# A change to a kernel

A Trainium2 kernel in raw Bass. Each change is traced through the code before it is run; then its result is given, and at the end why.

## The inputs

From the reference program:

~~~python
D_MODEL = 1024
BATCH = 1
SEQ = 512
DEPTH = 2
N_EVEN = (DEPTH + 1) // 2
N_ODD = DEPTH // 2
CHUNK = 64
EPS = 1e-6
RET_HEADS = 4
RET_DV = D_MODEL // 2 // RET_HEADS
RET_DK = RET_DV
ROPE_BASE = 10000.0
GLA_HEADS = 4
GLA_DV = D_MODEL // 2 // GLA_HEADS
GLA_DK = GLA_DV // 2
GLA_RANK = 16
GLA_TAU = 16.0
AB_SIZES = (RET_HEADS * RET_DK, RET_HEADS * RET_DK, RET_HEADS * RET_DV, RET_HEADS * RET_DV,
            GLA_HEADS * GLA_DK, GLA_HEADS * GLA_DK, GLA_HEADS * GLA_DV, GLA_HEADS * GLA_DV,
            GLA_RANK)
AB_IN = sum(AB_SIZES)
HGRN_DK = 128
HGRN_HEADS = D_MODEL // HGRN_DK
HGRN_DV = D_MODEL // HGRN_HEADS
C_IN = 4 * D_MODEL
D_FF = ((8 * D_MODEL // 3 + 255) // 256) * 256
N_EXPERTS = 8
TOP_K = 2
EXPERT_FF = 7 * D_MODEL // 2
OUT_SCALE = (2 * DEPTH) ** -0.5
DEPTH_2 = 1
N_HEADS_A = 8
HEAD_DIM_A = 64
ROPE_DIM_A = HEAD_DIM_A // 4
NOPE_DIM_A = HEAD_DIM_A - ROPE_DIM_A
KV_RANK = 128
IDX_HEADS = 8
IDX_DIM = 32
IDX_ROPE_DIM = IDX_DIM // 4
def setup_inputs(seed=0):
    out = dict(first_inputs(seed))
    for name, value in second_inputs(seed + 1).items():
        if name != "x":
            out[name + "_2"] = value
    return out
def setup_inputs(seed=0):
    import zlib
    import numpy as np
    out = dict(_drawn_inputs(seed))
    spreads = {}
    factors = {'gla_b_a2': 3.263,
     'ret_norm_g': 5.399,
     'gla_norm_g': 6.493,
     'hgrn_lb_logits': 6.296,
     'hgrn_norm_g': 4.775,
     'g_mix_2': 3.223,
     'g_kv_2': 7.817,
     'g_out_a_2': 8.0,
     'g_out_b_2': 8.0,
     'g_ffn_2': 5.864}
    for name, (base, spread) in spreads.items():
        noise = np.random.default_rng([zlib.crc32(name.encode()), seed]).standard_normal(out[name].shape)
        drawn = base * np.exp(spread * noise) if base else spread * noise
        out[name] = jnp.asarray(drawn.astype(out[name].dtype))
    for name, factor in factors.items():
        out[name] = (out[name] * factor).astype(out[name].dtype)
    return out
~~~

## The kernel

This version passes the check below. Parts that the changes do not touch are left out, as marked.

~~~python
from contextlib import ExitStack
import itertools
import concourse.bass as bass
from concourse import mybir
F32 = mybir.dt.float32
BF16 = mybir.dt.bfloat16
I32 = mybir.dt.int32
U32 = mybir.dt.uint32
ALU = mybir.AluOpType
ACT = mybir.ActivationFunctionType
AX = mybir.AxisListType
P = 128
T = 512
TT = T // P
D = 1024
KD = D // P
# ... lines 17 to 42 left out
    at, out = 0, {}
# ... lines 44 to 52 left out
        at, w = where[name]
# ... lines 54 to 99 left out
        self.sem = stack.enter_context(nc.semaphore(name))
# ... lines 101 to 104 left out
    def at(self, n):
        return n + self.base
# ... lines 107 to 120 left out
class Stages:
# ... lines 122 to 127 left out
    def sig(self, name, pool_dma=False):
        if name not in self.signals:
            self.signals[name] = Signal(self.nc, self.stack, name, True) if pool_dma else self.spare.pop()
        return self.signals[name]
# ... lines 132 to 134 left out
    def const(self, name):
        at, w = self.where[name]
        return self.consts[:, at:at + w]
# ... lines 138 to 142 left out
    def up(self):
        self.n += 1
        return 1
    def value(self):
        return self.base + self.n
def norm_stage(S, name, gain, shift=None, xn_dram=None, ahead=None, xn=None):
    nc, h, xT, ps = S.nc, S.h, S.xT, S.ps
    with ExitStack() as st:
# ... lines 151 to 153 left out
        squares, inverse, roots, normed, normed_a, turned, own, stored = (
            S.sig(x) for x in ("n_squares", "n_inverse", "n_roots", "n_normed", "n_normed_a", "n_turned", "n_own", "n_stored"))
        ident = S.const("ident")
        with nc.Block(name) as block:
# ... lines 158 to 169 left out
            def _(dve):
                o = Count(own)
                dve.wait_ge(squares.sem, squares.at(TT))
                nc.vector.tensor_scalar(ss[:, :], ss[:, :], 1.0 / D, EPS, ALU.mult, ALU.add).then_inc(own.sem, o.up())
# ... lines 174 to 220 left out
def load_chunk(S, sp, ring, c, w):
    loaded, at = S.sig(f"p_loaded{c % NW}"), 0
    for part in pieces(w):
        n = part.shape[1]
        sp.dma_start(ring[:, c % NW, :, at:at + n], part.rearrange("(k p) n -> p k n", p=P)).then_inc(loaded.sem, 16)
# ... lines 226 to 234 left out
        self.after = next(self.steps, None)
    def to(self, group, most=100):
# ... lines 237 to 242 left out
def project_stage(S, name, chunks, wring, sides=()):
    nc, xT, ps = S.nc, S.xT, S.ps
# ... lines 245 to 263 left out
    with ExitStack() as st:
# ... lines 265 to 267 left out
        summed = S.sig("p_summed")
# ... lines 269 to 274 left out
        def at(c, m):
            return next(i for i, g in enumerate(groups) if g[0] == c and g[1] == m)
# ... lines 277 to 280 left out
        with nc.Block(name) as block:
            @block.sync
            def _(sp):
                for c in range(NW, len(chunks)):
                    sp.wait_ge(summed.sem, summed.at(ends[c - NW]))
                    load_chunk(S, sp, wring, c, chunks[c][0])
            @block.tensor
            def _(pe):
                more = Beside([b.pe(pe) for b in beside])
                for i, g in enumerate(groups):
# ... lines 291 to 306 left out
                    last.then_inc(summed.sem, 1)
                    more.to(i - 2, 2)
                more.rest()
            def evacuate(eng, me):
                more = Beside([(b.act if me == "act" else b.dve)(eng) for b in beside])
                more.to(-1)
                for i, g in enumerate(groups):
# ... lines 314 to 318 left out
                    eng.wait_ge(summed.sem, summed.at(i + 1))
# ... lines 320 to 353 left out
class Angles:
    def __init__(self, S, pos_i, scratch, freqs, tables):
        self.S, self.pos_i, self.scratch, self.freqs, self.tables = S, pos_i, scratch, freqs, tables
        self.got, self.own, self.ready, self.sines = S.sig("a_got"), S.sig("a_own"), S.sig("a_ready"), S.sig("a_sines")
        self.steps = 0
    def load(self, sp, positions):
        sp.dma_start(self.pos_i, positions.partition_broadcast(P)).then_inc(self.got.sem, 16)
# ... lines 361 to 364 left out
    def dve(self, dve):
        nc, own = self.S.nc, self.own
# ... lines 367 to 372 left out
        for f, (cos, sin) in zip(self.freqs, self.tables):
# ... lines 374 to 379 left out
            for part in (TWO_PI_HI, TWO_PI_MID, TWO_PI_LO):
                nc.vector.scalar_tensor_tensor(sin, turns, -part, sin, ALU.mult, ALU.add).then_inc(own.sem, o.up())
# ... lines 382 to 386 left out
    def act(self, act):
        nc = self.S.nc
        yield -1
        for n, (cos, sin) in enumerate(self.tables):
            act.wait_ge(self.ready.sem, self.ready.at(n + 1))
            half_pi = self.S.const("freq")[:, 3:4]
            nc.scalar.activation(cos, cos, ACT.Sin, bias=half_pi, scale=-1.0).then_inc(self.sines.sem, 1)
# ... lines 394 to 401 left out
        self.S, self.angles, self.scratch, self.tiles = S, angles, scratch, tiles
        self.swapped, self.own = S.sig("r_swapped"), S.sig("r_own")
    def __call__(self, at, ready):
        self.at, self.ready = at, ready
        return self
    def pe(self, pe):
        nc, ps = self.S.nc, self.S.ps
# ... lines 409 to 415 left out
        nc, ps, own = self.S.nc, self.S.ps, self.own
# ... lines 417 to 431 left out
def retention_stage(S, q, k, v, mix):
    nc, ps = S.nc, S.ps
    NH = 4
    scored, decayed, summed, taken = S.sig("t_scored"), S.sig("t_decayed"), S.sig("t_summed"), S.sig("t_taken")
    decay = S.const("decay").rearrange("p (h t) -> p h t", h=NH)
    with ExitStack() as st:
        probs = S.sb("ret_probs", [P, 2, TT, T], F32, st)
        with nc.Block("retention") as block:
            @block.tensor
            def _(pe):
# ... lines 442 to 447 left out
                def outputs(h):
# ... lines 449 to 456 left out
                    last.then_inc(summed.sem, 1)
# ... lines 458 to 463 left out
            def _(dve):
                for h in range(NH):
                    if h >= 2:
                        dve.wait_ge(summed.sem, summed.at(h - 1))
# ... lines 468 to 473 left out
            def _(act):
                for h in range(NH):
                    act.wait_ge(summed.sem, summed.at(h + 1))
# ... lines 477 to 482 left out
class LogGate:
    def __init__(self, S, y, e, tiles, factor, group):
        self.S, self.y, self.e, self.tiles, self.factor, self.group = S, y, e, tiles, factor, group
        self.made, self.own, self.logs, self.low, self.out = (S.sig("g_" + x) for x in ("made", "own", "logs", "low", "out"))
        self.n_act = 0
    def __call__(self, at, ready):
        self.at, self.ready = at, ready
        return self
    def pe(self, pe):
        nc, ps = self.S.nc, self.S.ps
        for n, (lhsT, rhs, bias, dst) in enumerate(self.tiles):
# ... lines 494 to 499 left out
    def act(self, act):
        nc, ps, own = self.S.nc, self.S.ps, self.own
        o = Count(own)
        for n, (lhsT, rhs, bias, dst) in enumerate(self.tiles):
# ... lines 504 to 507 left out
            nc.scalar.activation(y, ps[7][0:r, :], ACT.Identity, bias=bias).then_inc(self.low.sem, 1)
# ... lines 509 to 513 left out
            nc.scalar.activation(e, e, ACT.Ln, bias=1.0).then_inc(self.logs.sem, 1)
# ... lines 515 to 517 left out
        for n, (lhsT, rhs, bias, dst) in enumerate(self.tiles):
# ... lines 519 to 532 left out
def gated_stage(S, name, n_packs, heads, q, k, logf, v, mix, head0):
    nc, ps = S.nc, S.ps
# ... lines 535 to 538 left out
    sig = S.sig
# ... lines 540 to 543 left out
    turned, turned_sb, updates, states, outs, taken = (
        sig(x) for x in ("q_turned", "q_turned_sb", "q_updates", "q_states", "q_outs", "q_taken"))
    restart = S.const("restart")
    masks = S.const("levels").bitcast(U32).rearrange("p (l i) -> p l i", l=L + 1)
    ident = S.const("ident")
    with ExitStack() as st:
# ... lines 550 to 566 left out
        with nc.Block(name) as block:
            @block.vector
            def _(dve):
# ... lines 570 to 573 left out
                def differ(p, l):
# ... lines 575 to 580 left out
                    nc.vector.tensor_tensor(dv, gv, gv[:, :, at:at + 1].broadcast_to([P, T // (2 * b), 2 * b]),
# ... lines 582 to 589 left out
                def pick(p, s):
# ... lines 591 to 596 left out
                    for hd in range(heads):
                        ins = nc.vector.copy_predicated(
                            sT[:, p % 2, hd, :, :], masks[:, l:l + 1, :].broadcast_to([P, TT, P]),
# ... lines 600 to 685 left out
            def _(pe):
                def score(p, s):
# ... lines 688 to 696 left out
                    for hd in range(heads):
                        r = slice(hd * W, (hd + 1) * W)
                        for c in range(TT):
                            cc = slice(c * P, (c + 1) * P)
                            last = nc.tensor.matmul(bank(p, s, hd)[:, cc], kx[r, cc], qx[r, cc], start=True, stop=True)
                    last.then_inc(scored.sem, 1)
                def turn(p):
# ... lines 704 to 706 left out
                    for c in range(TT):
                        last = nc.tensor.transpose(ps[4][:, c * P:(c + 1) * P], kd[:, c * P:(c + 1) * P], ident)
# ... lines 709 to 719 left out
                def bring_out(p):
# ... lines 721 to 726 left out
                    for hd in range(heads):
                        r = slice(hd * W, (hd + 1) * W)
                        for c in range(TT):
                            cc = slice(c * P, (c + 1) * P)
# ... lines 731 to 751 left out
def head_norm_stage(S, name, mix, width, gain_row, gate, ahead):
    nc, ps, xT = S.nc, S.ps, S.xT
    NH = D // width
    squares, own, inverse, roots, ready, gained, turned, taken, got = (
        S.sig("m_" + x) for x in ("squares", "own", "inverse", "roots", "ready", "gained", "turned", "taken", "got"))
    n_own = 0
    with ExitStack() as st:
        sq = S.sb(name + "_sq", [P, 2, D], F32, st)
        gains = S.sb(name + "_gains", [P, D], F32, st)
        ss = S.sb(name + "_ss", [P, TT, NH], F32, st)
        r = S.sb(name + "_r", [P, TT, NH], F32, st)
        with nc.Block(name) as block:
            @block.sync
            def _(sp):
                for at, src in gain_row:
                    n = src.shape[0]
                    sp.dma_start(gains[:, at:at + n], src.partition_broadcast(P)).then_inc(got.sem, 16)
# ... lines 769 to 791 left out
            def _(dve):
                nonlocal n_own
# ... lines 794 to 803 left out
                for t in range(TT):
                    m = mix[:, t, :].rearrange("p (h w) -> p h w", h=NH)
                    nc.vector.tensor_tensor(m, m, r[:, t, :].unsqueeze(2).broadcast_to([P, NH, width]), ALU.mult).then_inc(own.sem, o.up())
# ... lines 807 to 814 left out
                n_own = o.n
            @block.tensor
            def _(pe):
                for t in range(TT):
                    pe.wait_ge(ready.sem, ready.at(t + 1))
                    for half in range(2):
                        for kk in range(4):
                            c = 4 * half + kk
                            last = nc.tensor.transpose(ps[2 * t + half][:, kk * P:(kk + 1) * P],
                                                       mix[:, t, c * P:(c + 1) * P], S.const("ident"))
                        last.then_inc(turned.sem, 1)
        for s, n in ((squares, TT), (own, n_own), (inverse, 1), (roots, 1), (ready, TT), (turned, 8), (taken, 8),
# ... lines 827 to 830 left out
def swiglu_stage(S, name, letter, rows, hidden, units, weights, x_of, gather, emit):
    nc, ps = S.nc, S.ps
# ... lines 833 to 836 left out
    sig = lambda x: S.sig(letter + x)
# ... lines 838 to 841 left out
    y_ready, y_taken, y_turned, emitted, zeros_ready = (
        sig(x) for x in ("y_ready", "y_taken", "y_turned", "emitted", "zeros"))
    with ExitStack() as st:
        wg = S.sb(name + "_wg", [P, 2, KD, GROUP], F32, st)
        wu = S.sb(name + "_wu", [P, 2, KD, GROUP], F32, st)
        wd = S.sb(name + "_wd", [P, 2, 2, D], F32, st)
# ... lines 848 to 857 left out
        with nc.Block(name) as block:
# ... lines 859 to 873 left out
            def _(pe):
                pe.wait_ge(zeros_ready.sem, zeros_ready.at(1))
                with pe.Fori(0, units(pe)) as u:
# ... lines 877 to 882 left out
                    if gather is None:
                        pe.wait_ge(emitted.sem, emitted.at(per_unit * u))
# ... lines 885 to 910 left out
                    for s, (r0, n) in enumerate(subs):
                        for half in range(2):
                            for kk in range(4):
                                last = nc.tensor.transpose(ps[4 + 2 * s + half][0:n, kk * P:(kk + 1) * P],
                                                           yT[:, 4 * half + kk, r0:r0 + n], S.const("ident"))
# ... lines 916 to 929 left out
            def _(dve):
                nc.vector.memset(zero[:, :], 0.0).then_inc(zeros_ready.sem, 1)
                with dve.Fori(0, units(dve)) as u:
# ... lines 933 to 949 left out
                    for s, (r0, n) in enumerate(subs):
                        for half in range(2):
                            dve.wait_ge(y_turned.sem, y_turned.at(per_unit * u + 2 * s + half + 1))
                            emit(u, s, half, ps[4 + 2 * s + half][0:n, :]).then_inc(emitted.sem, 1)
# ... lines 954 to 958 left out
def ffn_stage(S, M):
    nc, a, ps, h, xT = S.nc, S.a, S.ps, S.h, S.xT
    ROWS, NG = T // 2, D_FF // GROUP
    SUBS = ROWS // P
    N = 2 * NG
    NC, AHEAD, LATE = 6 * D // 512, 2, 1
    loaded, hidden = [S.sig("s_loaded0"), S.sig("s_loaded1")], [S.sig("s_hidden0"), S.sig("s_hidden1")]
    gate_up, gated = [S.sig("s_gate_up0"), S.sig("s_gate_up1")], [S.sig("s_gated0"), S.sig("s_gated1")]
    freed, y_ready, emitted = S.sig("s_freed0"), S.sig("s_y_ready"), S.sig("s_emitted")
    ada_loaded = [S.sig("d_loaded0"), S.sig("d_loaded1")]
    got, c_ready, turned, biased, own, summed, rows_made = (
        S.sig("d_" + x) for x in ("got", "c", "turned", "biased", "own", "summed", "rows"))
    ada_freed = S.sig("d_row_out")
    n_own = 0
    with ExitStack() as st:
        wg = S.sb("ffn_wg", [P, 2, KD, GROUP], F32, st)
        wu = S.sb("ffn_wu", [P, 2, KD, GROUP], F32, st)
        wd = S.sb("ffn_wd", [P, 2, 2, D], F32, st)
        gated_sb = S.sb("ffn_gs", [P, 2, ROWS], F32, st)
        hid = S.sb("ffn_hid", [P, 2, ROWS], F32, st)
        wa = S.sb("ada_w", [P, 2, KD, 512], F32, st)
        part = S.sb("ada_part", [P, 6 * D], F32, st)
        small = S.sb("ada_small", [6 * KD + KD, P], F32, st)
        cT = S.sb("ada_c", [P, KD], F32, st)
        def load_group(sp, n):
            b, f = n % 2, slice((n % NG) * GROUP, (n % NG + 1) * GROUP)
            sp.dma_start(wg[:, b, :, :], a["ffn_w_gate"][0][:, f].rearrange("(k p) f -> p k f", p=P)).then_inc(loaded[b].sem, 16)
            sp.dma_start(wu[:, b, :, :], a["ffn_w_up"][0][:, f].rearrange("(k p) f -> p k f", p=P)).then_inc(loaded[b].sem, 16)
            sp.dma_start(wd[:, b, :, :], a["ffn_w_down"][0][f, :].rearrange("(j p) d -> p j d", p=P)).then_inc(loaded[b].sem, 16)
        def ahead(sp):
            sp.dma_start(small[0:48, :], a["b_ada_2"][0].rearrange("(m p) -> m p", p=P)).then_inc(got.sem, 16)
# ... lines 990 to 995 stand in the diff
            def _(sp):
                for n in range(2, N):
                    sp.wait_ge(freed.sem, freed.at(n - 1))
                    load_group(sp, n)
                    c = n - AHEAD
                    if 0 <= c < NC:
                        if c >= 2:
                            sp.wait_ge(ada_freed.sem, ada_freed.at(c - 1))
                        sp.dma_start(wa[:, c % 2, :, :], a["w_ada_2"][0][:, c * 512:(c + 1) * 512].rearrange(
                            "(k p) n -> p k n", p=P)).then_inc(ada_loaded[c % 2].sem, 16)
            @block.tensor
            def _(pe):
                pe.wait_ge(got.sem, got.at(32))
                nc.tensor.transpose(ps[7][:, 0:56], small[:, :], S.const("ident")[0:56, 0:56]).then_inc(turned.sem, 1)
                pe.wait_ge(biased.sem, biased.at(1))
                pe.wait_ge(c_ready.sem, c_ready.at(1))
                for n in range(N):
# ... lines 1013 to 1021 left out
                    if g == 0 and u:
                        pe.wait_ge(emitted.sem, emitted.at(4 * u))
# ... lines 1024 to 1029 left out
                                                        start=(g == 0 and j == 0), stop=(g == NG - 1 and j == 1),
                                                        skip_group_check=True)
                                if g == NG - 1 and j == 1:
                                    last.then_inc(y_ready.sem, 1)
                    if g < NG - 1:
                        last.then_inc(freed.sem, 1)
                    else:
# ... lines 1037 to 1054 stand in the diff
                nc.scalar.activation(cT[:, :], ps[7][:, 48:56], ACT.Silu).then_inc(c_ready.sem, 1)
                for n in range(N):
                    for j in range(2):
                        act.wait_ge(gate_up[j].sem, gate_up[j].at(n + 1))
                        act.wait_ge(hidden[j].sem, hidden[j].at(n))
                        nc.scalar.activation(gated_sb[:, j, :], ps[4 + j][:, 0:ROWS], ACT.Silu).then_inc(gated[j].sem, 1)
            @block.vector
            def _(dve):
                nonlocal n_own
                o = Count(own)
                def modulate(c, k):
                    if k == 0:
                        dve.wait_ge(ada_loaded[c % 2].sem, ada_loaded[c % 2].at(16 * (c // 2 + 1)))
                    else:
                        dve.wait_ge(own.sem, o.value())
                    dst, w = part[:, c * 512:(c + 1) * 512], wa[:, c % 2, k, :]
# ... lines 1071 to 1075 left out
                    if k == KD - 1:
                        dve.wait_ge(own.sem, o.value())
                        dve.sem_inc(ada_freed.sem, 1)
                dve.wait_ge(turned.sem, turned.at(1))
                nc.vector.tensor_copy(M.bias[:, :], ps[7][:, 0:48]).then_inc(biased.sem, 1)
                dve.wait_ge(c_ready.sem, c_ready.at(1))
                for n in range(N):
                    u, g, c = n // NG, n % NG, n - AHEAD - LATE
                    for j in range(2):
# ... lines 1085 to 1087 left out
                        if 0 <= c < NC:
                            for k in range(4 * j, 4 * j + 4):
                                modulate(c, k)
                    if g == NG - 1:
                        for s in range(SUBS):
                            for half in range(2):
                                dve.wait_ge(y_ready.sem, y_ready.at(4 * u + 2 * s + half + 1))
# ... lines 1095 to 1115 stand in the diff
        self.S, self.z, self.keys, self.scale, self.small = S, z, keys, scale, small
        self.own, self.lb_exp, self.sig_f, self.sig_k, self.made, self.logs, self.kept = (
            S.sig("h_" + x) for x in ("own", "exp", "sig_f", "sig_k", "made", "logs", "kept"))
        self.n_own = 0
    def __call__(self, at, ready):
        self.at, self.ready = at, ready
# ... lines 1122 to 1124 left out
    def dve(self, dve):
        nc, own, lg, z, keys = self.S.nc, self.own, self.S.lb_logits, self.z, self.keys
# ... lines 1127 to 1131 left out
        nc.vector.tensor_tensor(e, lg[:, :, :], m.unsqueeze(1).broadcast_to([P, 2, KD]), ALU.subtract).then_inc(own.sem, o.up())
# ... lines 1133 to 1152 left out
        self.n_own = o.n
    def act(self, act):
        nc, own, z, keys = self.S.nc, self.own, self.z, self.keys
# ... lines 1156 to 1169 left out
    def close(self):
        for s, n in ((self.own, self.n_own), (self.lb_exp, 1), (self.sig_f, KD), (self.sig_k, KD), (self.made, KD),
                     (self.logs, KD), (self.kept, KD)):
            s.base += n
def mixer1(S):
    a = S.a
    w = a["c_w_in"][0]
    with ExitStack() as st:
        mix = S.sb("mix1", [P, TT, D], F32, st)
        gate = S.sb("gate1", [P, TT, D], F32, st)
        heads = mix[:, :, :].rearrange("p t (h d) -> p t h d", h=8)
        with ExitStack() as st2:
            v = S.sb("v1", [P, TT, D], F32, st2)
# ... lines 1183 to 1212 left out
def route_stage(S, R):
    nc, a, ps, xT = S.nc, S.a, S.ps, S.xT
    S_ = S.sig
    got, logits, own, gates_in, gates_e, chosen, placed, zeroed, ids, blanked = (
        S_("o_" + x) for x in ("got", "logits", "own", "gates_in", "gates_e", "chosen", "placed", "zeroed", "ids", "blanked"))
    cleared, scattered = S_("o_cleared", pool_dma=True), S_("o_scattered", pool_dma=True)
    n_own = 0
    with ExitStack() as st:
# ... lines 1221 to 1238 left out
        row = S.sb("router_row", [P, TT, 2], F32, st)
# ... lines 1240 to 1243 left out
        blank = S.sb("router_blank", [P, D], F32, st)
        with nc.Block("route") as block:
# ... lines 1246 to 1250 left out
            def _(pe):
# ... lines 1252 to 1258 left out
                for t in range(TT):
                    for u in range(t + 1):
                        nc.tensor.matmul(ps[4 + t % 2][:, t * 8:t * 8 + 8], S.const("before") if u == t else S.const("ones"),
                                         both[:, u, :], start=(u == 0), stop=(u == t))
                for u in range(TT):
                    last = nc.tensor.matmul(ps[6][:, 0:8], S.const("ones"), both[:, u, :], start=(u == 0), stop=(u == TT - 1))
                last.then_inc(placed.sem, 1)
            @block.scalar
            def _(act):
                act.wait_ge(zeroed.sem, zeroed.at(2))
                act.dma_start(R.y.rearrange("(a p) d -> p a d", p=P),
                              blank[:, :].unsqueeze(1).broadcast_to([P, ROWS_MAX // P, D])).then_inc(blanked.sem, 16)
# ... lines 1271 to 1274 left out
            def _(dve):
                nonlocal n_own
                o = Count(own)
                iota8 = S.const("iota16")[:, 0:8]
# ... lines 1279 to 1291 left out
                for c in range(2):
                    nc.vector.tensor_tensor(hot[:, :, c, :], iota8.unsqueeze(1).broadcast_to([P, TT, 8]),
                                                   top_f[:, :, c:c + 1].broadcast_to([P, TT, 8]), ALU.is_equal).then_inc(own.sem, o.up())
# ... lines 1295 to 1317 left out
                for c in range(2):
                    nc.vector.tensor_tensor_scan(upto[:, c, :], S.const("ones")[:, 0:8], need[:, c, :], 0.0, ALU.mult,
# ... lines 1320 to 1332 left out
                nc.vector.tensor_tensor(pos[:, :, :], pos[:, :, :], first[:, :].unsqueeze(1).broadcast_to([P, TT, 8]),
# ... lines 1334 to 1338 left out
                nc.vector.tensor_reduce(row[:, :, :], prod[:, :, :, :], AX.X, ALU.add).then_inc(own.sem, o.up())
                dve.wait_ge(own.sem, o.value())
                nc.vector.tensor_copy(R.row[:, :, :], row[:, :, :]).then_inc(ids.sem, 1)
                nc.vector.tensor_copy(token_i[:, :], S.const("token")).then_inc(ids.sem, 1)
                for c in range(2):
                    nc.vector.tensor_tensor(past[:, c, :, :], S.const("iota16").unsqueeze(2).broadcast_to([P, 16, 8]),
                                            upto[:, c, :].unsqueeze(1).broadcast_to([P, 16, 8]), ALU.is_ge).then_inc(own.sem, o.up())
# ... lines 1346 to 1353 left out
                n_own = o.n
            @block.gpsimd
            def _(pool):
# ... lines 1357 to 1362 left out
                for t in range(TT):
                    for c in range(2):
                        pool.indirect_dma_start(
                            out=R.token_of_row, out_offset=bass.IndirectOffsetOnAxis(ap=R.row[:, t, c:c + 1], axis=0),
                            in_=token_i[:, t:t + 1], in_offset=None).then_inc(scattered.sem, 16)
                pool.wait_ge(scattered.sem, scattered.at(16 * 2 * TT))
        for s, n in ((got, 16), (logits, TT), (own, n_own), (gates_in, 1), (gates_e, 1), (chosen, 1), (placed, 1),
                     (zeroed, 2), (cleared, 16), (blanked, 16), (scattered, 32 * TT), (ids, 2)):
            s.base += n
class ExpertRows:
    def __init__(self, S, R, size, st):
        self.S, self.R = S, R
        self.rows, self.row0 = UNIT_ROWS[size], FIRST_ROW[size]
        self.xg = S.sb(f"rows{size}_x", [P, 2, D], F32, st)
        self.xu = S.sb(f"rows{size}_xt", [P, KD, self.rows], F32, st)
        self.yrow = S.sb(f"rows{size}_y", [P, 2, D], F32, st)
# ... lines 1379 to 1381 left out
        self.turned, self.stored, self.x_ready = (S.sig(f"e{size}_{x}") for x in ("turned", "stored", "x_ready"))
        self.emitted = S.sig(f"s{size}_emitted")
    def fetch(self, pool, u):
        S, nc, R = self.S, self.S.nc, self.R
        pool.wait_ge(self.turned.sem, self.turned.at(2 * len(self.subs) * u))
        settle(pool, S.sig("passed_pool"))
        for s, (r0, n) in enumerate(self.subs):
# ... lines 1389 to 1391 left out
        for s, (r0, n) in enumerate(self.subs):
# ... lines 1393 to 1395 left out
    def turn(self, pe, u):
        S, nc = self.S, self.S.nc
        pe.wait_ge(self.gathered.sem, self.gathered.at(16 * len(self.subs) * (u + 1)))
        pe.wait_ge(self.emitted.sem, self.emitted.at(2 * len(self.subs) * u))
        settle(pe, S.sig("passed_pe"))
        for s, (r0, n) in enumerate(self.subs):
            for half in range(2):
                for kk in range(4):
                    c = (4 * half + kk) * P
                    last = nc.tensor.transpose(S.ps[4 + 2 * s + half][:, kk * P:kk * P + n], self.xg[0:n, s, c:c + P],
                                               S.const("ident")[0:n, 0:n])
                last.then_inc(self.turned.sem, 1)
    def place(self, dve, u):
        S, nc = self.S, self.S.nc
        for s, (r0, n) in enumerate(self.subs):
            for half in range(2):
                dve.wait_ge(self.turned.sem, self.turned.at(2 * len(self.subs) * u + 2 * s + half + 1))
                src = S.ps[4 + 2 * s + half][:, :].rearrange("p (k r) -> p k r", k=4)[:, :, 0:n]
                g = S.gains[:, 3, 4 * half:4 * half + 4].unsqueeze(2).broadcast_to([P, 4, n])
# ... lines 1415 to 1421 left out
    def store(self, act, u):
        for s, (r0, n) in enumerate(self.subs):
            act.wait_ge(self.emitted.sem, self.emitted.at(2 * len(self.subs) * u + 2 * s + 2))
# ... lines 1425 to 1430 left out
def moe1(S):
    nc, a = S.nc, S.a
    with ExitStack() as st:
        R = Routing()
        R.gates = S.sb("gates", [P, TT, 2], F32, st)
        R.row = S.sb("row_of", [P, TT, 2], I32, st)
        R.expert = S.sb("expert_of", [P, 2, 16], I32, st)
        R.units = S.sb("n_units", [P, 2], I32, st)
        R.xn = nc.dram_tensor("xn_rows", (T, D), F32, kind="Internal").ap()
        R.y = nc.dram_tensor("y_rows", (ROWS_MAX, D), F32, kind="Internal").ap()
# ... lines 1441 to 1454 left out
def combine_stage(S, R):
    nc = S.nc
    got, own = S.sig("c_got", pool_dma=True), S.sig("c_own")
    with ExitStack() as st:
        yg = S.sb("combine_y", [P, TT, 2, D], F32, st)
        with nc.Block("combine") as block:
            @block.gpsimd
            def _(pool):
                for t in range(TT):
                    for c in range(2):
                        pool.indirect_dma_start(out=yg[:, t, c, :], out_offset=None, in_=R.y,
                                                in_offset=bass.IndirectOffsetOnAxis(ap=R.row[:, t, c:c + 1], axis=0),
# ... lines 1467 to 1478 left out
def row_norm_stage(S, name, gain):
    nc, h = S.nc, S.h
    got, squares, own, inverse, roots, ready = (S.sig("w_" + x) for x in ("got", "squares", "own", "inverse", "roots", "ready"))
    with ExitStack() as st:
        junk = S.sb(name + "_sq", [P, TT, D], F32, st)
        g = S.sb(name + "_g", [P, D], F32, st)
        ss = S.sb(name + "_ss", [P, TT], F32, st)
        r = S.sb(name + "_r", [P, TT], F32, st)
        with nc.Block(name) as block:
            @block.sync
            def _(sp):
                sp.dma_start(g[:, :], gain.partition_broadcast(P)).then_inc(got.sem, 16)
# ... lines 1491 to 1497 left out
            def _(dve):
                o = Count(own)
                dve.wait_ge(squares.sem, squares.at(TT))
                nc.vector.tensor_scalar(ss[:, :], ss[:, :], 1.0 / D, EPS, ALU.mult, ALU.add).then_inc(own.sem, o.up())
# ... lines 1502 to 1510 left out
class Latent:
    def __init__(self, S, A, st):
        self.S, self.A = S, A
        self.got, self.squares, self.inverse, self.roots, self.own, self.normed, self.turned, self.copied, self.made, self.cleared = (
            S.sig("l_" + x) for x in ("got", "squares", "inverse", "roots", "own", "normed", "turned", "copied", "made", "cleared"))
# ... lines 1516 to 1522 left out
        self.at, self.ready = at, ready
        self.first = at(1, 3) + 1
        return self
    def load(self, sp):
        a, uk = self.S.a, self.uk
        sp.dma_start(uk[:, :, 16:64], a["w_uk_2"][0]).then_inc(self.got.sem, 16)
        sp.dma_start(self.g[:, :], a["g_kv_2"][0].partition_broadcast(P)).then_inc(self.got.sem, 16)
        sp.dma_start(self.uv[:, :, :], a["w_uv_2"][0]).then_inc(self.got.sem, 16)
    def act(self, act):
        nc, ps, A = self.S.nc, self.S.ps, self.A
# ... lines 1533 to 1546 left out
        nc, ps, A, own = self.S.nc, self.S.ps, self.A, self.own
# ... lines 1548 to 1569 left out
        nc, ps, A = self.S.nc, self.S.ps, self.A
# ... lines 1571 to 1575 left out
            last = nc.tensor.transpose(ps[7][:, t * P:(t + 1) * P], A.lat[:, t, :], self.S.const("ident"))
# ... lines 1577 to 1594 left out
def attention_stage(S, A, iq, ik, iw, mix):
    nc, ps = S.nc, S.ps
# ... lines 1597 to 1600 left out
    dots, relus, own, weighed = (S.sig("i_" + x) for x in ("dots", "relus", "own", "weighed"))
    logits, masked, exps, turned, copied_dve, copied_act, summed, taken, prepared, inverse = (
        S.sig("x_" + x) for x in ("logits", "masked", "exps", "turned", "copied_dve", "copied_act", "summed", "taken", "set",
                                  "inverse"))
    ident = S.const("ident")
    with ExitStack() as st:
# ... lines 1607 to 1625 left out
        with nc.Block("attention") as block:
            @block.tensor
            def _(pe):
# ... lines 1629 to 1642 left out
                for i in range(N + 2):
# ... lines 1644 to 1671 left out
                    if 0 <= j < N:
# ... lines 1673 to 1685 left out
                        last.then_inc(summed.sem, 1)
            @block.scalar
            def _(act):
# ... lines 1689 to 1698 left out
                for i in range(N + 1):
                    if i < N:
                        K = keys_of(i)
                        for hd in range(2):
                            act.wait_ge(masked.sem, masked.at(2 * i + hd + 1))
                            nc.scalar.activation(lg[:, i % 3, hd, 0:K], lg[:, i % 3, hd, 0:K], ACT.Exp, scale=-1.0,
                                                 bias=low[:, i, hd:hd + 1],
                                                 accum_out=rsum[:, i, hd:hd + 1]).then_inc(exps.sem, 1)
                    j = i - 1
                    if 0 <= j < N:
                        K = keys_of(j)
                        act.wait_ge(turned.sem, turned.at(2 * j + 2))
                        if j >= 2:
                            act.wait_ge(summed.sem, summed.at(j - 1))
                        nc.scalar.activation(pT[:, j % 2, 1, 0:K], ps[5][:, 0:K], ACT.Copy).then_inc(copied_act.sem, 1)
            @block.vector
            def _(dve):
# ... lines 1716 to 1738 left out
                nc.vector.tensor_scalar(future[:, :], S.const("causal"), -1.0, None, ALU.mult).then_inc(prepared.sem, 1)
# ... lines 1740 to 1753 left out
                for t in range(1, TT):
                    d = work[:, t - 1, t * P:(t + 1) * P]
                    nc.vector.tensor_tensor(d, d, S.const("causal"), ALU.add).then_inc(own.sem, o.up())
# ... lines 1757 to 1759 left out
                for i in range(N + 3):
# ... lines 1761 to 1775 left out
                    if 0 <= j < N:
                        K = keys_of(j)
                        dve.wait_ge(turned.sem, turned.at(2 * j + 1))
                        if j >= 2:
                            dve.wait_ge(summed.sem, summed.at(j - 1))
# ... lines 1781 to 1786 left out
                    if 0 <= j < N and j % 4 == 3:
# ... lines 1788 to 1790 left out
                        dve.wait_ge(summed.sem, summed.at(j + 1))
# ... lines 1792 to 1860 left out
def modulation(S, stack):
    M = Routing()
    M.col = S.sb("mod_col", [P, 48], F32, stack)
    M.bias = S.sb("mod_bias", [P, 48], F32, stack)
    M.gain1 = S.sb("mod_gain1", [P, KD], F32, stack)
    M.gain2 = S.sb("mod_gain2", [P, KD], F32, stack)
    M.rows = S.sb("mod_rows", [P, 2, D], F32, stack)
    return M
def peer_stage(S, G, qT, keysT, h2, M, mix):
    nc, a, ps, h, xT = S.nc, S.a, S.ps, S.h, S.xT
    ident = S.const("ident")
# ... lines 1872 to 1874 left out
    scored, copied, own, exps_in, exps, chosen = (S.sig("u_" + x) for x in ("scored", "copied", "own", "exps_in", "exps", "chosen"))
# ... lines 1876 to 1885 left out
    turned, turned_out, mixed, scaled, joined = (S.sig("v_" + x) for x in ("turned", "turned_out", "mixed", "scaled", "joined"))
# ... lines 1887 to 1893 left out
    with ExitStack() as st:
# ... lines 1895 to 1900 left out
        at = S.sb("peer_at", [P, H, NK], U32, st)
        half = vi
# ... lines 1903 to 1923 left out
        with nc.Block("peer") as block:
            @block.sync
            def _(sp):
                w_out, w_q = a["w_out_2"][0], a["w_peer_q_2"][0]
                for hf, src in enumerate((a["g_out_a_2"][0], a["g_out_b_2"][0])):
                    sp.dma_start(out_gain[:, hf * 512:(hf + 1) * 512], src.partition_broadcast(P)).then_inc(got_gains.sem, 16)
# ... lines 1930 to 1975 left out
            def _(pe):
# ... lines 1977 to 1996 left out
                            src = xT[:, k, tile(t)] if what == "rows" else mix[:, t, k * P:(k + 1) * P]
# ... lines 1998 to 2038 left out
                nc.tensor.transpose(ps[4][:, 0:P], keys, ident).then_inc(keys_turned.sem, 1)
# ... lines 2040 to 2165 left out
            def _(dve):
                o = Count(own)
                def choose(t, h0=0, h1=H):
# ... lines 2169 to 2187 left out
                    nc.vector.tensor_tensor(cand[:, hs, :, :], v[:, hs, 0, :].unsqueeze(3).broadcast_to(wide),
                                            v[:, hs, 1, :].unsqueeze(2).broadcast_to(wide), ALU.add).then_inc(own.sem, o.up())
# ... lines 2190 to 2233 left out
                def gates(t):
# ... lines 2235 to 2240 left out
                    nc.vector.tensor_tensor(g, g, total[:, :, :].broadcast_to([P, H, NK]), ALU.mult).then_inc(own.sem, o.up())
# ... lines 2242 to 2252 left out
                def join(t):
                    for hf in range(2):
                        sl = slice(hf * 512, (hf + 1) * 512)
                        dve.wait_ge(mixed.sem, mixed.at(2 * t + hf + 1))
                        nc.vector.tensor_tensor(acc[:, sl], ps[2 + hf][:, :], M.rows[:, 0, sl], ALU.mult).then_inc(scaled.sem, 1)
                        dve.wait_ge(scaled.sem, scaled.at(2 * t + hf + 1))
                        nc.vector.tensor_tensor(h[:, t, sl], h[:, t, sl], acc[:, sl], ALU.add).then_inc(joined.sem, 1)
                def invert_h(t):
                    dve.wait_ge(h_squares.sem, h_squares.at(t + 1))
                    invert(ss[:, t, 2:3], D).then_inc(h_inverse.sem, 1)
# ... lines 2263 to 2304 left out
                for t in range(TT):
# ... lines 2306 to 2342 left out
                    nc.vector.tensor_tensor(acc[:, :], acc[:, :], M.rows[:, 1, :], ALU.mult).then_inc(fin.sem, 1)
# ... lines 2344 to 2357 left out
def start_stage(S, wa, ahead):
    nc, a, ps = S.nc, S.a, S.ps
    got, turned, copied = S.sig("start"), S.sig("n_turned"), S.sig("n_normed")
    vectors = [a["norm_mix_g"][0], a["norm_ffn_g"][0], a["norm_mix_g"][1], a["norm_ffn_g"][1], a["g_mix_2"][0], a["g_ffn_2"][0],
               a["hgrn_lb_logits"][0], a["hgrn_lb_logits"][1], a["gla_b_a2"][0]]
    with ExitStack() as st:
        lines = S.sb("start_lines", [66, P], F32, st)
        with nc.Block("start") as block:
# ... lines 2366 to 2378 left out
            def _(pe):
                pe.wait_ge(got.sem, got.at(16 * 12))
                nc.tensor.transpose(ps[7][:, 0:66], lines[:, :], S.const("ident")[0:66, 0:66]).then_inc(turned.sem, 1)
# ... lines 2382 to 2456 left out
def run_stages(S, out):
    S.columns = S.sb("columns", [P, 66])
    S.gains = S.columns[:, 0:48].rearrange("p (g k) -> p g k", g=6)
    S.lb_logits = S.columns[:, 48:64].rearrange("p (g k) -> p g k", g=2)
    S.gla_bias = S.columns[:, 64:66]
    M = modulation(S, S.stack)
# ... lines 2463 to 2479 left out
        S = Stages(nc, stack)
        S.where, n_const = const_layout()
        S.consts = S.sb("consts", [P, n_const])
        S.h = S.sb("h", [P, TT, D])
        S.xT = S.sb("xT", [P, KD, T])
        S.ps = [stack.enter_context(nc.psum_tensor(f"bank{b}", [P, BANK], F32)) for b in range(8)]
        S.a = a
# ... lines 2487 to 2514 left out
~~~

## The check

Each version is built for the chip and then run in the instruction-level simulator with its race detector on. The run must end, and the outputs must be finite and agree with the reference within bounds. A version can fail by a data race, a semaphore race, a deadlock, NaN or inf, wrong values, a read of memory that it has not written, or a refusal by the build. The simulator fills memory that was never written with NaN and refuses most reads of bytes that still belong to an earlier tile.

## Change 1, to the kernel above

~~~diff
--- before.py
+++ after.py
@@ -990,6 +990,8 @@
             sp.dma_start(small[48:56, :], a["c_2"][0].rearrange("(m p) -> m p", p=P)).then_inc(got.sem, 16)
             load_group(sp, 0)
             load_group(sp, 1)
+            for i, p_ in enumerate((2, 5)):
+                sp.dma_start(M.rows[:, i, :], a["b_ada_2"][0][p_ * D:(p_ + 1) * D].partition_broadcast(P)).then_inc(got.sem, 16)
         norm_stage(S, "norm1", S.gains[:, 1, :], ahead=ahead)
         with nc.Block("ffn") as block:
             @block.sync
@@ -1037,18 +1039,17 @@
                         nc.tensor.matmul(ps[4][0:1, 0:1], S.const("ones")[0:1, 0:1], S.const("ones")[0:1, 0:1], start=True,
                                          stop=True).then_inc(freed.sem, 1)
                 pe.wait_ge(own.sem, own.at(NC * KD))
-                for m in range(48):
-                    last = nc.tensor.matmul(ps[6][:, m:m + 1], part[:, m * P:(m + 1) * P], S.const("ones")[:, 0:1],
-                                            start=True, stop=True)
-                last.then_inc(summed.sem, 1)
-                pe.wait_ge(own.sem, own.at(NC * KD + 1))
-                pe.wait_ge(emitted.sem, emitted.at(8))
                 for i, p_ in enumerate((2, 5)):
-                    for m in range(KD):
-                        col = M.col[:, p_ * KD + m:p_ * KD + m + 1].broadcast_to([P, P])
-                        last = nc.tensor.matmul(ps[2 * i + m // 4][:, (m % 4) * P:(m % 4 + 1) * P], col,
-                                                S.const("ident"), start=True, stop=True)
-                last.then_inc(rows_made.sem, 1)
+                    for half in range(2):
+                        at = p_ * D + half * 512
+                        nc.tensor.matmul(ps[(4, 5, 7, 6)[2 * i + half]][:, :], S.const("ones"), part[:, at:at + 512], start=True,
+                                         stop=True).then_inc(rows_made.sem, 1)
+                pe.wait_ge(emitted.sem, emitted.at(5))
+                for p_ in (0, 1, 3, 4):
+                    for m in range(p_ * KD, (p_ + 1) * KD):
+                        last = nc.tensor.matmul(ps[0][:, m:m + 1], part[:, m * P:(m + 1) * P], S.const("ones")[:, 0:1],
+                                                start=True, stop=True)
+                    last.then_inc(summed.sem, 1)
             @block.scalar
             def _(act):
                 act.wait_ge(biased.sem, biased.at(1))
@@ -1095,21 +1096,25 @@
                                 dst = h[:, u * SUBS + s, half * 512:(half + 1) * 512]
                                 nc.vector.tensor_tensor(dst, dst, ps[2 * s + half][:, :], ALU.add).then_inc(emitted.sem, 1)
                 dve.wait_ge(biased.sem, biased.at(1))
-                dve.wait_ge(summed.sem, summed.at(1))
-                nc.vector.tensor_tensor(M.col[:, :], ps[6][:, 0:48], M.bias[:, :], ALU.add).then_inc(own.sem, o.up())
+                dve.wait_ge(got.sem, got.at(64))
+                for i in range(2):
+                    for half in range(2):
+                        dve.wait_ge(rows_made.sem, rows_made.at(2 * i + half + 1))
+                        row = M.rows[:, i, half * 512:(half + 1) * 512]
+                        nc.vector.tensor_tensor(row, row, ps[(4, 5, 7, 6)[2 * i + half]][:, :], ALU.add).then_inc(own.sem, o.up())
+                dve.wait_ge(summed.sem, summed.at(4))
+                for p_ in (0, 3):
+                    cols = slice(p_ * KD, (p_ + 2) * KD)
+                    nc.vector.tensor_tensor(M.col[:, cols], ps[0][:, cols], M.bias[:, cols], ALU.add).then_inc(own.sem, o.up())
                 dve.wait_ge(own.sem, o.value())
                 for gain, p_, i in ((M.gain1, 1, 4), (M.gain2, 4, 5)):
                     nc.vector.scalar_tensor_tensor(gain[:, :], M.col[:, p_ * KD:(p_ + 1) * KD], 1.0, S.gains[:, i, :],
                                                    ALU.add, ALU.mult).then_inc(own.sem, o.up())
-                dve.wait_ge(rows_made.sem, rows_made.at(1))
-                for i in range(2):
-                    for half in range(2):
-                        nc.vector.tensor_copy(M.rows[:, i, half * 512:(half + 1) * 512], ps[2 * i + half][:, :]).then_inc(own.sem, o.up())
                 n_own = o.n
         for s, n in ((loaded[0], 48 * NG), (loaded[1], 48 * NG), (hidden[0], N), (hidden[1], N), (gate_up[0], N),
                      (gate_up[1], N), (gated[0], N), (gated[1], N), (freed, N), (y_ready, 8), (emitted, 8),
-                     (ada_loaded[0], 16 * (NC // 2)), (ada_loaded[1], 16 * (NC // 2)), (got, 32), (c_ready, 1), (turned, 1),
-                     (biased, 1), (own, n_own), (summed, 1), (rows_made, 1), (ada_freed, NC)):
+                     (ada_loaded[0], 16 * (NC // 2)), (ada_loaded[1], 16 * (NC // 2)), (got, 64), (c_ready, 1), (turned, 1),
+                     (biased, 1), (own, n_own), (summed, 4), (rows_made, 4), (ada_freed, NC)):
             s.base += n
 class HgrnGates:
     def __init__(self, S, z, keys, scale, small):
~~~

### Trace

1. The diff, in order.
 - `ahead`: two broadcast DMAs into `M.rows[:, 0/1, :]`, each adding 16 to `got`.
 - PE tail: the 48 column sums in bank 6 and the identity broadcasts in banks 0-3 go. Four `ones` matmuls into banks 4, 5, 7, 6 arrive, with `rows_made` +1 each. Then come 32 column sums into `ps[0]`, after `emitted.at(5)`, with `summed` +1 per group of eight. The waits `own.at(NC * KD + 1)` and `emitted.at(8)` go.
 - DVE tail: a wait `got.at(64)`, four adds into `M.rows`, two adds into `M.col`, then the gains. The four copies go.
 - Base updates: `got` 64, `summed` 4, `rows_made` 4.

2. Shapes of the new operands. `b_ada_2[0][2048:3072]` and `[5120:6144]` are 1024 values each, broadcast to 128 partitions, which matches `M.rows[:, i, :]` with D = 1024. The matmul takes `ones` (used in `route_stage` as a 128-row stationary operand) and `part[:, at:at + 512]`. Its output is [128, 512] F32, exactly one 2 KiB bank. With i = 0 `at` is 2048, 2560; with i = 1 it is 5120, 5632, the last ending at 6144 = 6 * D. Each output partition holds the sum over partitions, the value that the old route built by a column and a broadcast. Each DVE add has one PSUM input and one SBUF input, which the Trainium skill's page on PSUM allows.

3. Is `part` complete? PE waits `own.at(NC * KD)` = 12 * 8 = 96. D_FF is 2816; a GROUP of 256 would give NG = 11, N = 22, and `c = n - 3` then runs to 11 at n = 14. `modulate` is called 96 times; its increments are left out, but the wait itself is unchanged and no DVE increment of `own` is moved before it. The added row adds come after that loop, so they cannot fill the 96.

4. Do banks 4-7 still have readers when the new matmuls write? ACT reads `ps[4 + j]` in its Silu and signals `gated[j]`. DVE forms `hid` and ACT waits `hidden[j].at(n)` for reuse. PE's final down matmuls consume `hid`; their wait is in lines left out. DVE's bank 7 copy precedes `biased`, and ACT's Silu of `ps[7][:, 48:56]` precedes `c_ready`; PE waits for both before its loop. The old code already used bank 4 (the dummy matmul) and bank 6 at this end. Nothing printed shows an open reader.

5. Is `emitted.at(5)` enough for bank 0? Emission number is 4u + 2s + half + 1. The last read of `ps[0]` is u = 1, s = 0, half = 0, hence number 5. Banks 1-3 may still be read for emissions 6, 7, 8, but PE now writes only bank 0. No other engine's instruction increments `emitted` in the printed stage. The removed `emitted.at(8)` guarded banks 1-3, which the tail no longer writes. DVE's reads at 6-8 are in different banks, so no bank collision follows.

6. Column sums: p_ = 0, 1, 3, 4 write columns 0-15 and 24-39 of `ps[0]`. DVE waits `summed.at(4)`, then reads 0:16 and 24:40, exactly the written ones. Each is a one-matmul group with `start=True`, so a cleared flag in the bank loses nothing. `M.col` columns 16:24 and 40:48 are now unwritten; the printed readers are `M.gain1` (8:16) and `M.gain2` (32:40), both written. Other readers are left out.

7. Row adds: `rows_made.at(1)` to `at(4)` follow the four matmul increments, and PE matmuls complete in program order. No cycle arises: DVE reaches this tail after all eight emissions, and PE needs only 96 of `own` and 5 of `emitted`. Before the gains, `dve.wait_ge(own.sem, o.value())` covers the `M.col` adds. The `n_own`, `summed` and `rows_made` bases agree with the counts.

8. The `got` semaphore. Before the change two DMAs raised it: `small[0:48, :]` and `small[48:56, :]`, 32 in all, and PE waits `got.at(32)` before transposing `small`. Thus 32 meant both had landed. Now `ahead` issues four DMAs that all increment `got`: the two `small` loads, then, after `load_group` 0 and 1, the two row loads. The total is 64. Is a wait at 32 still tied to the first two?

9. No wait stands between the `small` loads and the row loads in `ahead`; all are issued one after another on SP. The PE line is an unchanged context line, still `pe.wait_ge(got.sem, got.at(32))`. The Trainium skill's page on DMA says that completion is not FIFO per issuing engine, and that two DMAs in flight sharing a semaphore can let a wait pass before the earlier one has landed, because the later one's increments fill the count. Here, for instance, 16 from `small[0:48]` and 16 from `M.rows[:, 0, :]` make 32 while `small[48:56]` is missing.

10. Does something else order it? `ahead` is passed to `norm_stage`; its inner lines are left out, so a wait there is not visible. `norm_stage` takes no `got` signal as an argument, and the only printed waits on `got` are PE's 32 and DVE's 64. The DVE wait for the full 64 is sound, but it comes at the end of the stage. The intervening weight loads make early row completion unlikely in time, yet they order nothing.

11. What the early release touches: PE reads `small[:, :]` whole for the transpose into `ps[7][:, 0:56]`, from which come `M.bias` and `cT`. So the same fault also leaves the DMA write of `small` unordered with the PE read.

12. Weighing: arithmetic, banks and counts hold up on the printed lines. The one fault is the shared `got`, where the wait at 32 can be met by different increments out of 64. Timing would probably keep values right, so the detector's semaphore report is the expected first failure, ahead of a plain data race on `small`. The residual doubt is an ordering in the left-out lines of `norm_stage`.

Verdict before the run: it fails with a semaphore race (chance of passing: 22 in 100).

### Result

The version failed with a semaphore race.

~~~text
SemaphoreRace: PE (I-1877) waits for semaphore $194 d_got >= 33, which can be met by SP (I-1745) (incremented it to 17), SP (I-1746) (incremented it to 33) and also by SP (I-1753) (incremented it to 49), SP (I-1754) (incremented it to 65): on hardware the wait may pass after either.
~~~

## Trying a fix

Steps 8 and 9 found this fault: PE's wait for `d_got` at 33 is `got.at(32)` on base 1, SP I-1745 and I-1746 are likely the `small` loads, and I-1753 and I-1754 the row loads. The wait must count all four, 64, which needs no new signal.

~~~diff
--- before.py
+++ after.py
@@ -1008,5 +1008,5 @@
             @block.tensor
             def _(pe):
-                pe.wait_ge(got.sem, got.at(32))
+                pe.wait_ge(got.sem, got.at(64))
                 nc.tensor.transpose(ps[7][:, 0:56], small[:, :], S.const("ident")[0:56, 0:56]).then_inc(turned.sem, 1)
                 pe.wait_ge(biased.sem, biased.at(1))
~~~

At 64 no proper subset of the four DMAs can pass PE's wait, so both `small` loads have landed before the transpose. All four are issued in `ahead`, before the "ffn" block, so no deadlock is expected, and the base update of 64 already agrees. What remains is a second fault hidden by the first: a bank reader or a reader of the `M.col` columns 16:24 and 40:48 in left-out lines. Chance of passing: 88 in 100.

The patched version passed the check.

The run confirms that counting all four loads clears the semaphore race and that no second fault shows in the simulator; the patched version was not run on a chip. The patch cures the fault but orders more than needed: PE's transpose now also waits for the row loads, which it does not read, so that overlap is given up. A separate signal for the row loads, waited for by DVE alone, would keep it, so the wait did not have to count all four.

## Why change 1 failed

The deciding rule is the one on the Trainium skill's DMA page: completion is not FIFO per issuing engine, so a later DMA that shares a semaphore can fill an earlier one's count. Before the change 32 was the full total of `got`, and that protected the transpose. By that page a chip could be harmed too: stale `small` would enter `M.bias` and `cT`. The message's numbers fit the order of issue in `ahead`: the six numbers between I-1746 and I-1753 match the six weight loads of the two `load_group` calls.

The trace in hindsight. One sentence of step 2 is inexact: the old column had `M.bias` added before its broadcast, so the new matmul holds that value without the bias, which the row adds supply from `b_ada_2`. Steps 8 and 9 decided the case and hold, except that step 9 calls PE's wait a context line: it is unchanged, but it stands in the printed kernel, outside the hunks of the diff. Step 10 left open a wait in the unprinted part of `norm_stage`; the message settles that no order there satisfied the checker. Steps 3 and 4 leaned on left-out lines, for the `own` increments and for PE's wait on `hid`; the patched version keeps that code, and its pass bears on the simulator only. Step 11's unordered read of `small` is the same fault, absent from the patched version.

To carry over. When DMAs are added to a semaphore already in use, check every earlier wait on it: a wait below the new total is safe only if the increments of the later DMAs are ordered after that wait, or after the increments which it counts.
